# A change to a kernel

A Trainium2 kernel in raw Bass. Each change is traced through the code before it is run; then its result is given, and at the end why.

## The inputs

From the reference program:

~~~python
D_MODEL = 1024
BATCH = 1
SEQ = 512
DEPTH = 1
CHUNK = 64
N_META = 16
PAD = CHUNK - N_META
A_KDIM = 128
A_HEADS = D_MODEL // A_KDIM
A_FDIM = A_HEADS * A_KDIM
A_WIDTH = D_MODEL // 2
A_VDIM = A_WIDTH // A_HEADS
POOL_WINDOWS = (2, 4, 8, 16)
B_GROUPS = 4
B_WIDTH = D_MODEL // 2
B_GDIM = B_WIDTH // B_GROUPS
N_BRANCH = 2
SPLITS = (A_FDIM, 2 * A_FDIM, 2 * A_FDIM + A_WIDTH, 2 * A_FDIM + 2 * A_WIDTH,
          2 * A_FDIM + 2 * A_WIDTH + B_WIDTH, 2 * A_FDIM + 2 * A_WIDTH + B_WIDTH + D_MODEL)
IN_COLS = 2 * A_FDIM + 2 * A_WIDTH + B_WIDTH + N_BRANCH * D_MODEL
D_FF = ((8 * D_MODEL // 3 + 127) // 128) * 128
CONV_W = 3
EPS = 1e-6
BLOCK_Q = 128
RMS_EPS = 1e-6
MLA_HEADS = 16
MLA_Q_RANK = 256
MLA_KV_RANK = 128
MLA_NOPE_DIM = 64
MLA_ROPE_DIM = 32
MLA_V_DIM = 64
MLA_WIDTH = MLA_HEADS * MLA_V_DIM
MLA_SCALE = 1.0 / math.sqrt(MLA_NOPE_DIM + MLA_ROPE_DIM)
ROPE_THETA = 10000.0
FOX_HEADS = 16
FOX_HEAD_DIM = 64
FOX_WIDTH = FOX_HEADS * FOX_HEAD_DIM
def setup_inputs(seed=0):
    out = dict(first_inputs(seed))
    for name, value in second_inputs(seed + 1).items():
        if name != "x":
            out[name + "_2"] = value
    return out
def setup_inputs(seed=0):
    import zlib
    import numpy as np
    out = dict(_drawn_inputs(seed))
    spreads = {}
    factors = {'b_f': 8.0, 'conv_b': 7.901}
    for name, (base, spread) in spreads.items():
        noise = np.random.default_rng([zlib.crc32(name.encode()), seed]).standard_normal(out[name].shape)
        drawn = base * np.exp(spread * noise) if base else spread * noise
        out[name] = __import__('jax').numpy.asarray(drawn.astype(out[name].dtype))
    for name, factor in factors.items():
        out[name] = (out[name] * factor).astype(out[name].dtype)
    return out
~~~

## The kernel

This version passes the check below. Parts that the changes do not touch are left out, as marked.

~~~python
from contextlib import ExitStack
import numpy as np
import concourse.bass as bass
from concourse import mybir
F32 = mybir.dt.float32
F32R = mybir.dt.float32r
BF16 = mybir.dt.bfloat16
U8 = mybir.dt.uint8
ALU = mybir.AluOpType
ACT = mybir.ActivationFunctionType
AX = mybir.AxisListType
P = 128
D = 1024
KT = D // P
NM = 16
SEQ = 512
T = NM + SEQ
HALF = T // 2
# ... lines 19 to 21 left out
D_FF = 2816
FT = D_FF // P
# ... lines 24 to 32 left out
QW = NOPE + ROPE
DV = 64
QB = SEQ // P
# ... lines 36 to 41 left out
ROWS = {}
for _name, _n in (("norm1", 8), ("lb0", 8), ("lb1", 8), ("bf", 8), ("head", 4), ("pscale", 4), ("norm2", 8),
                  ("final", 8), ("pre", 8), ("qn", 2), ("kvn", 1)):
    ROWS[_name] = (sum(n for _, n in ROWS.values()), _n)
# ... lines 46 to 76 left out
        self.unit, self.col, self.kt, self.x, self.k0 = unit, col, kt, x, k0
        self.mode, self.slot, self.first, self.last, self.name = mode, slot, first, last, name
class Plan:
    def __init__(self):
        self.units = []
        self.pieces = []
# ... lines 83 to 85 left out
        self.slot, self.before = [], []
        self.last, self.next_slot = {}, 0
    def unit(self, parts, kt, cols, own_place=False):
# ... lines 89 to 98 left out
    def piece(self, name, unit, col, kt, x, mode="full", slot=0, k0=0, first=True, last=True):
# ... lines 100 to 106 left out
    pl = Plan()
# ... lines 108 to 129 left out
    pl.pool_unit = pl.unit([("w_pool", 0, 0, 512, 0)], 1, 512, own_place=True)
# ... lines 131 to 177 left out
    pl.ukv = pl.unit([("w_ukv_2", 0, 0, 2048, 0)], 1, 2048)
    pl.uq = [pl.unit([("w_uq", 0)], 2, 1024)]
    pl.next_slot = 1 - pl.next_slot
# ... lines 181 to 213 left out
def build_program(nc: bass.Bass, a, out):
    pl = make_plan()
    NU = len(pl.units)
    ctx = ExitStack()
    with ctx:
        def at(name, shape, dt, offset):
            size = int(np.prod(shape[1:])) * {F32: 4, F32R: 4, BF16: 2, U8: 1}[dt]
            return nc.alloc_sbuf_tensor_at(name, shape, dt, offset=offset), offset + size
        def sem(name):
            return ctx.enter_context(nc.semaphore(name))
# ... lines 224 to 234 left out
        prm, o = at("prm", [P, 256], F32, o)
        ident, o = at("ident", [P, P], F32, o)
        ones, o = at("ones", [P, P], F32, o)
# ... lines 238 to 240 left out
        small, o = at("small", [P, 128], F32, o)
# ... lines 242 to 244 left out
        A = (o + 31) // 32 * 32
        B = A + KT * T * 4
        C = B + 2 * KT * T * 4
        hT, _ = at("hT", [P, KT, T], F32, A)
        mix, _ = at("mix", [P, KT, T], F32, A)
        omla, _ = at("omla", [P, KT, SEQ], F32, A)
        zhi, e = at("zhi", [P, KT, T], F32R, B)
        zlo, _ = at("zlo", [P, KT, T], F32R, e)
# ... lines 253 to 270 left out
        AVOFF = e
# ... lines 272 to 293 left out
        assert e2 + 4 * T * 4 <= B
        ga2, _ = at("ga2", [P, 4, T], F32, C)
        ga = lambda k: pin[:, k, 0:T] if k < 4 else ga2[:, k - 4, :]
        oahi, e2 = at("oahi", [P, 4, T], F32R, C + 10240)
        oalo, e2 = at("oalo", [P, 4, T], F32R, e2)
        hT2, _ = at("hT2", [P, KT, T], F32, AVOFF)
        ghi, e = at("ghi", [P, FT, SEQ], F32R, C)
        glo, e = at("glo", [P, FT, SEQ], F32R, e)
        ub = [at(f"ub{i}", [P, T], F32, e + i * T * 4)[0] for i in range(2)]
        e += 2 * T * 4
        cb = [at(f"cb{i}", [P, SEQ], F32, e + i * SEQ * 4)[0] for i in range(2)]
        e += 2 * SEQ * 4
# ... lines 306 to 316 stand in the diff
        Pm = [at(f"Pm{i}", [P, 1344], F32, e + i * 1344 * 4)[0] for i in range(2)]
        e += 2 * 1344 * 4
        PT = [at(f"PT{i}", [P, 14 * P], F32, e + i * 14 * P * 4)[0] for i in range(2)]
        e += 2 * 14 * P * 4
        cqhi, e = at("cqhi", [P, 2, T], F32R, e)
        cqlo, e = at("cqlo", [P, 2, T], F32R, e)
        ckhi, e = at("ckhi", [P, T], F32R, e)
        cklo, e = at("cklo", [P, T], F32R, e)
        qh = [at(f"qh{i}", [P, SEQ], F32, e + i * SEQ * 4)[0] for i in range(2)]
        e += 2 * SEQ * 4
# ... lines 327 to 331 left out
        fgt, _ = at("fgt", [64, 2, T], F32, YOFF)
        assert e <= N0, (e, N0)
        yhi, e = at("yhi", [P, KT, SEQ], F32R, YOFF)
        ylo, e = at("ylo", [P, KT, SEQ], F32R, e)
        MIXOFF = e
        mix2, e = at("mix2", [P, KT, SEQ], F32, e)
        fq, e = at("fq", [P, 2, SEQ], F32, e)
        fk, e = at("fk", [P, 2, T], F32, e)
        assert e <= C + 95616, e - C
        mtok, _ = at("mtok", [P, QB, D], F32, C + 16384)
        fjunk, _ = at("fjunk", [P, 4, QB, 256], F32, YOFF)
        gpost, _ = at("gpost", [P, D], F32, C + 32768)
        PS = ctx.enter_context(nc.psum_tensor("PS", [P, 8, 512], F32))
# ... lines 345 to 351 stand in the diff
        w_landed = [sem(f"w_landed{i}") for i in range(2)]
        w_split = sem("w_split")
        pe_mark = sem("pe_mark")
        acc_free = [sem(f"acc_free{i}") for i in range(2)]
        act_step, dve_step = sem("act_step"), sem("dve_step")
        x_in, prm_in, const_in, late_in = sem("x_in"), sem("prm_in"), sem("const_in"), sem("late_in")
        const_ready, prm_turned, prm_ready = sem("const_ready"), sem("prm_turned"), sem("prm_ready")
        x_turned, h_copied = sem("x_turned"), sem("h_copied")
        lb_sub, lb_exp, lb_ready = sem("lb_sub"), sem("lb_exp"), sem("lb_ready")
        v_turned, v_copied = sem("v_turned"), sem("v_copied")
        f_ready, ln_ready, a_ready = sem("f_ready"), sem("ln_ready"), sem("a_ready")
        sub_ready, exp_ready, mul_ready = sem("sub_ready"), sem("exp_ready"), sem("mul_ready")
        qd_exp, qd_ready = sem("qd_exp"), sem("qd_ready")
        kd_turned, kdt_ready, upd_done, s_ready = sem("kd_turned"), sem("kdt_ready"), sem("upd_done"), sem("s_ready")
        sc_done, sc_copied, c0_copied = sem("sc_done"), sem("sc_copied"), sem("c0_copied")
        o_done, o_copied = sem("o_done"), sem("o_copied")
        pd_ready, obhi_ready = sem("pd_ready"), sem("obhi_ready")
        osq, ossd, orn, on_ready, oahi_ready, oa_ready = (sem("osq"), sem("ossd"), sem("orn"), sem("on_ready"),
                                                          sem("oahi_ready"), sem("oa_ready"))
        spilled, h_back = sem("spilled"), sem("h_back")
        mix_ready, mix2_ready = sem("mix_ready"), sem("mix2_ready")
        mixhi_ready, mixz_ready = sem("mixhi_ready"), sem("mixz_ready")
        c_ready, silu_ready, ghi_ready, g_ready = sem("c_ready"), sem("silu_ready"), sem("ghi_ready"), sem("g_ready")
        h1_ready, meta_turned, h1_meta = sem("h1_ready"), sem("meta_turned"), sem("h1_meta")
        ht_turned, ht_copied = sem("ht_turned"), sem("ht_copied")
        fl_ready, fl_abs, cum_ready, kr_ready = sem("fl_ready"), sem("fl_abs"), sem("cum_ready"), sem("kr_ready")
        xv_turned, xv_copied = sem("xv_turned"), sem("xv_copied")
        ysilu, ygt, yhi_r, y_ready = sem("ysilu"), sem("ygt"), sem("yhi_r"), sem("y_ready")
        fmixhi, fmix = sem("fmixhi"), sem("fmix")
        fin_sq, fin_sum, fin_rstd, fin_out, out_done = sem("fin_sq"), sem("fin_sum"), sem("fin_rstd"), sem("fin_out"), sem("out_done")
        class Norm:
            def __init__(self, name, src, K, n, width, sqb, ztb, rbb, gain, dst, lhs=None):
# ... lines 384 to 398 stand in the diff
        class Attn:
            def __init__(self, name):
                self.s_done, self.m_ready = sem(name + "s_done"), sem(name + "m_ready")
                self.p_exp, self.p_ready = sem(name + "p_exp"), sem(name + "p_ready")
                self.g_turned, self.pt_a, self.pt_v = sem(name + "g_turned"), sem(name + "pt_a"), sem(name + "pt_v")
                self.o_done, self.o_ready = sem(name + "o_done"), sem(name + "o_ready")
        mla, fox = Attn("mla_"), Attn("fox_")
        hspill = nc.dram_tensor("hspill", [P, KT * T], F32, kind="Internal").ap()
        def acc_full(name, rows=slice(0, P)):
            s = 2 * pl.tile[name][0]
            return PS[rows, s:s + 2, 0:HALF]
        def acc_real(name, rows=slice(0, P), n=SEQ):
            return PS[rows, 2 * pl.tile[name][0], 0:n]
        def halves(t):
            return t.rearrange("p (a b) -> p a b", a=2)
        def tile_done(eng, name):
            eng.wait_ge(pe_mark, pl.tile[name][1])
        def tile_free(ins, name):
            ins.then_inc(acc_free[pl.tile[name][0]], 1)
        def tile_freed(eng, name):
            slot, _, uses = pl.tile[name]
            eng.wait_ge(acc_free[slot], uses + 1)
# ... lines 421 to 450 left out
        ATT_OFF = [0, 144, 416, 816]
        ATT_N = [144, 272, 400, 528]
# ... lines 453 to 461 left out
        def _(sp):
            for i in range(QB):
                sp.dma_start(xt[:, i, :], a["x"][0, P * i:P * (i + 1), :]).then_inc(x_in, 16)
            sp.dma_start(xm[:, :], a["meta_tokens"]).then_inc(x_in, 16)
# ... lines 466 to 469 left out
            def load(u):
                parts, kt, cols = pl.units[u]
                s = u % 2
                if u >= 2:
                    sp.wait_ge(w_split, 2 * (u - 1))
                for part in parts:
                    if part[0] == "w_uq":
                        src = a["w_uq_2"][0].rearrange("(k p) (h c) -> p k h c", p=P, c=QW)
                        dst = raw[s][:, :].rearrange("p (k h c) -> p k h c", k=2, h=8)
                        hs = slice(part[1], part[1] + 8)
                        for k in range(2):
                            for d0, s0, n in ((0, 0, QW), (96, NOPE + 16, 16), (112, NOPE, 16)):
                                sp.dma_start(dst[:, k, :, d0:d0 + n], src[:, k, hs, s0:s0 + n])\
# ... lines 483 to 486 left out
                    if name == "w_pool":
                        src = a["w_pool"][0].rearrange("g c d -> c g d")
                        dst = raw[s][:, 0:512].rearrange("p (g d) -> p g d", g=4)
                    else:
                        src = dram(name)[row0:row0 + kt * P, col0:col0 + n].rearrange("(k p) c -> p k c", p=P)
                        dst = raw[s][:, 0:kt * cols].rearrange("p (k c) -> p k c", k=kt)[:, :, d0:d0 + n]
                    sp.dma_start(dst, src).then_inc(w_landed[s], 16)
# ... lines 494 to 500 stand in the diff
                if u == spill_at:
                    sp.wait_ge(norm1.z_ready, KT)
                    sp.dma_start(hspill, hT[:, :, :].rearrange("p k t -> p (k t)")).then_inc(spilled, 16)
                if u == back_at:
                    sp.wait_ge(oa_ready, 4)
                    sp.wait_ge(spilled, 16)
                    sp.dma_start(hT2[:, :, :].rearrange("p k t -> p (k t)"), hspill).then_inc(h_back, 16)
                if u == gpost_at:
# ... lines 509 to 516 stand in the diff
                sp.dma_start(out[0, P * i:P * (i + 1), :], mtok[:, i, :]).then_inc(out_done, 16)
            sp.wait_ge(out_done, 16 * QB)
        @block.gpsimd
        def _(pool):
            nc.gpsimd.memset(ident[:, :], 0.0).then_inc(const_ready, 1)
            nc.gpsimd.memset(ones[:, :], 1.0).then_inc(const_ready, 1)
            nc.gpsimd.memset(pair1[:, :], 0.0).then_inc(const_ready, 1)
            pool.wait_ge(const_ready, 3)
            nc.gpsimd.affine_select(out=ident[:, :], in_=ident[:, :], compare_op=ALU.not_equal, fill=1.0,
# ... lines 526 to 549 left out
        def _(pe):
            mm, tr = nc.tensor.matmul, nc.tensor.transpose
            X = {"z": (zhi, zlo), "ob": (obhi, oblo), "oa": (oahi, oalo), "g": (ghi, glo), "cq": (cqhi, cqlo),
                 "y": (yhi, ylo), "mx": (zhi, zlo)}
            at_piece = [0]
            def gemm_pair(names, x_wait):
                parts = [gemm_steps(name) for name in names]
                for k in range(KT):
                    pe.wait_ge(x_wait, k + 1)
                    ends = [step(k) for step in parts]
                for ins in ends:
                    ins.then_inc(pe_mark, 1)
# ... lines 562 to 569 left out
            def gemm_steps(name):
# ... lines 571 to 575 left out
                pe.wait_ge(w_split, 2 * p.unit + 2)
                slot, _, uses = pl.tile[name]
                if p.first and uses:
                    pe.wait_ge(acc_free[slot], uses)
                W = [t[:, 0:kt * cols].rearrange("p (k c) -> p k c", k=kt)
                     for t in ((wphi, wplo) if p.x == "pd" else (hi[s], lo[s]))]
                def step(k):
                    for w, x in ((0, 0), (0, 1), (1, 0)):
                        first = p.first and k == 0 and w == 0 and x == 0
                        last = p.last and k == p.kt - 1 and w == 1
                        if p.mode == "values":
                            t0, _ = chunk(p.k0)
                            lhs = (ckhi, cklo)[x][:, t0:t0 + P]
# ... lines 589 to 591 left out
                        elif p.mode == "tokens":
                            lhs = X["mx"][x][:, k, P * p.k0:P * p.k0 + P]
                            outs = [(PS[:, 2 * slot, 0:256], lhs, W[w][:, k, :])]
                        else:
                            lhs = W[w][:, k, p.col:p.col + P]
                            if p.x == "pd":
                                xs = (pdhi, pdlo)[x][p.k0 % 2][:, :]
                            elif p.x == "ckv":
                                xs = (ckhi, cklo)[x][:, :]
                            else:
                                xs = X[p.x][x][:, p.k0 + k, :]
                            if p.mode == "full":
                                outs = [(PS[:, 2 * slot + b, 0:HALF], lhs, xs[:, HALF * b:HALF * (b + 1)])
                                        for b in range(2)]
                            else:
                                t0 = NM if p.mode == "real" and p.x != "g" else 0
                                outs = [(PS[:, 2 * slot, :], lhs, xs[:, t0:t0 + SEQ])]
                        for o_, l_, r_ in outs:
                            ins = mm(o_, l_, r_, start=first, stop=last)
# ... lines 611 to 616 stand in the diff
                        ins = mm(PS[:, 6 + b, 0:HALF], lhs[:, :], n.sqb[k % 2][:, HALF * b:HALF * (b + 1)],
                                 start=k == 0, stop=k == n.K - 1)
                    ins.then_inc(n.sq_used, 1)
            pe.wait_ge(const_ready, 6)
            pe.wait_ge(x_in, 16 * (QB + 1))
            for k in range(KT):
                ins = tr(PS[:, 5, NM * k:NM * (k + 1)], xm[:, P * k:P * (k + 1)], ident[0:NM, 0:NM])
# ... lines 624 to 632 left out
            tr(PS[:, 4, P:P + NROW2], prow[0:NROW2, 1, :], ident[0:NROW2, 0:NROW2]).then_inc(prm_turned, 1)
# ... lines 634 to 644 left out
            def rec_step(p, i):
                b = 9 * p
                if i == 0:
                    pe.wait_ge(mul_ready, 8 * p + 1)
                    e = E[b % 2]
                    for hh in range(2):
# ... lines 651 to 655 left out
                        else:
                            pe.wait_ge(norm1.rb_ready, 1)
# ... lines 658 to 719 left out
                for c in range(5):
# ... lines 721 to 729 left out
                    for hh in range(2):
                        h = 2 * p + hh
                        sc = sc0[:, hh, :] if c == 0 else scT[:, 4 * hh + c - 1, :]
                        dst = PS[64 * hh:64 * hh + 64, bank, 0:n]
# ... lines 734 to 772 left out
            stats(norm2, ones)
            for j in range(FT // 2):
                if j == 0:
                    gemm_pair([("u", 0), ("u", 1)], norm2.z_ready)
                else:
                    for m in range(2):
                        gemm(("u", 2 * j + m))
                for m in range(2):
                    gemm(("vv", 2 * j + m))
            pe.wait_ge(g_ready, FT)
            for j in range(4):
# ... lines 784 to 796 stand in the diff
                        pe.wait_ge(ht_copied, r - 1)
                    for k in range(4):
# ... lines 799 to 806 stand in the diff
            stats(normq, ones)
            gemm(("kpe", 0))
            pe.wait_ge(normq.rb_ready, 1)
            stats(normk, ones)
            turn_h(4, 5)
            gemm(("kpe", 1))
            turn_h(6, 7)
            pe.wait_ge(ht_copied, 8)
            for i in range(5):
                for j in range(2):
                    gemm(("mv", i, j), normk.z_ready if i + j == 0 else None)
# ... lines 818 to 935 left out
        def _(act):
            A_ = nc.scalar.activation
            steps = [0]
            def tick(ins):
                steps[0] += 1
                ins.then_inc(act_step, 1)
            def settle():
                act.wait_ge(act_step, steps[0])
            for name, half, dst in ROW_LOADS:
                src = a[name]
                flat = {1: "(t p) -> t p", 2: "l (t p) -> (l t) p", 3: "l w (t p) -> (l w t) p"}[len(src.shape)]
                r0, n = ROWS[dst]
                n = 16 if name == "lb_logits" else n
                r0 -= P * half
                act.dma_start(prow[r0:r0 + n, half, :], src.rearrange(flat, p=P)).then_inc(prm_in, 16)
            act.dma_start(cstage[:, 0:P], a["c_causal"]).then_inc(const_in, 16)
            act.dma_start(cstage[:, P:P + HEADS], a["c_pick"]).then_inc(const_in, 16)
            act.dma_start(cstage[:, P + HEADS:], a["c_level"]).then_inc(const_in, 16)
            act.dma_start(inv_n[:, :], a["c_inv"]).then_inc(const_in, 16)
            with nc.allow_non_contiguous_dma(reason="sixteen biases, one for each of sixteen partitions"):
# ... lines 956 to 966 stand in the diff
            def norm_hi(n, k):
                act.wait_ge(n.zt_ready, k + 1)
                A_(n.dst(k)[0], n.ztb[k % 2][:, :], ACT.Copy).then_inc(n.zhi_ready, 1)
            for k in range(KT):
                act.wait_ge(h_copied, k + 2)
                norm_sq(norm1, k)
            act.wait_ge(lb_sub, 1)
            A_(lbe, lbt, ACT.Exp).then_inc(lb_exp, 1)
            norm_rb(norm1)
            for k in range(KT):
                norm_hi(norm1, k)
            def rec_step(p, i):
                b = 9 * p
                def level_exp(x):
# ... lines 981 to 983 left out
                    A_(v, v, ACT.Exp).then_inc(exp_ready, 1)
# ... lines 985 to 992 left out
                elif i == 7:
                    act.wait_ge(sc_done, 8 * p + 6)
                    A_(E[(b + 8) % 2][:, :, :], av[p % 2][:, :, :], ACT.Exp).then_inc(qd_exp, 1)
                elif i == 9:
                    for c in range(5):
                        t0, n = chunk(c)
                        act.wait_ge(o_done, 5 * p + c + 1)
                        A_(oT[:, p, t0:t0 + n], PS[:, 6 + c % 2, 0:n], ACT.Copy).then_inc(o_copied, 1)
            def rec_after(p):
                act.wait_ge(sub_ready, 8 * p + 2)
                t = E[(9 * p + 1) % 2][:, :, :]
                A_(t, t, ACT.Exp).then_inc(exp_ready, 1)
# ... lines 1005 to 1009 left out
            for name, hooks in order:
# ... lines 1011 to 1017 left out
                src = acc_full(name)
# ... lines 1019 to 1026 left out
                elif kind == "f":
# ... lines 1028 to 1032 left out
                    A_(t, t, ACT.Ln).then_inc(ln_ready, 1)
                elif kind == "og":
                    tile_free(A_(halves(og[:, h, :]), src, ACT.Silu), name)
                elif kind == "pool":
                    A_(halves(obhi[:, h, :]), src, ACT.Copy, scale=col("pscale", h)).then_inc(obhi_ready, 1)
                elif kind == "g":
# ... lines 1039 to 1042 left out
                    dst = mix[:, name[2], :] if h == 0 else ga(name[2])
# ... lines 1044 to 1049 left out
            for t in range(2):
                A_(E[0][:, t, :], oT[:, t, :], ACT.Square).then_inc(osq, 1)
            for t in range(4):
# ... lines 1053 to 1057 left out
                A_(E[1][:, t % 2, :], E[1][:, t % 2, :], ACT.Exp, scale=-0.5).then_inc(orn, 1)
                act.wait_ge(on_ready, t + 1)
                A_(oahi[:, t, :], oT[:, t, :], ACT.Copy).then_inc(oahi_ready, 1)
                if t < 2:
                    A_(E[0][:, t, :], oT[:, t + 2, :], ACT.Square).then_inc(osq, 1)
# ... lines 1063 to 1065 left out
            for k in range(KT):
                act.wait_ge(mix_ready, k + 1)
                A_(zhi[:, k, :], mix[:, k, :], ACT.Copy).then_inc(mixhi_ready, 1)
# ... lines 1069 to 1072 left out
            for k in range(KT):
                norm_hi(norm2, k)
            for j in range(FT // 2):
                for k in (2 * j, 2 * j + 1):
                    tile_done(act, ("u", k))
                    if k >= 2:
                        act.wait_ge(c_ready, k - 1)
                    tile_free(A_(halves(ub[k % 2][:, :]), acc_full(("u", k)), ACT.Copy), ("u", k))
                for k in (2 * j, 2 * j + 1):
                    act.wait_ge(c_ready, k + 1)
                    A_(cb[k % 2][:, :], cb[k % 2][:, :], ACT.Silu).then_inc(silu_ready, 1)
                for k in (2 * j, 2 * j + 1):
                    tile_freed(act, ("vv", k))
# ... lines 1086 to 1100 stand in the diff
                    A_(htok[:, r // 2, SEQ * (r % 2):SEQ * (r % 2 + 1)], PS[:, 4 + r % 2, :], ACT.Copy)\
                        .then_inc(ht_copied, 1)
            def compressed(k, name):
                tile_done(act, name)
                tile_free(A_(halves(cqT[:, k, :]), acc_full(name), ACT.Copy), name)
# ... lines 1106 to 1111 stand in the diff
            norm_rb(normq)
            norm_sq(normk, 0)
            act.wait_ge(normq.zt_ready, 2)
            norm_rb(normk)
            for k in range(2):
                norm_hi(normq, k)
            norm_hi(normk, 0)
            h_out(4, 5)
            tile_done(act, ("kpe", 0))
            f0, f1 = fgt[0:HEADS, 0, :], fgt[0:HEADS, 1, :]
            A_(halves(f0), acc_full(("kpe", 0), slice(0, HEADS)), ACT.Identity, bias=fbias[0:HEADS, :])\
# ... lines 1123 to 1128 left out
            A_(f1, f1, ACT.Ln, bias=ones[0:HEADS, 0:1]).then_inc(fl_abs, 1)
# ... lines 1130 to 1135 left out
            def attention(A, project, between):
                for h in range(HEADS + 2):
                    project(h)
                    for i in range(4):
                        if h < HEADS:
# ... lines 1141 to 1144 left out
                            dst = Pm[h % 2][:, ATT_OFF[i]:ATT_OFF[i] + ATT_N[i]]
                            dst = halves(dst) if i == 3 else dst
                            A_(dst, s_view(i), ACT.Exp, bias=negmax[:, s:s + 1],
                               accum_out=rowsum[:, s:s + 1]).then_inc(A.p_exp, 1)
                        if h >= 2 and i == 0:
                            x, r = h - 2, 64 * (h % 2)
                            act.wait_ge(A.o_done, x + 1)
                            A_(omla[r:r + 64, x // 2, :], PS[r:r + 64, 7, :], ACT.Copy).then_inc(A.o_ready, 1)
# ... lines 1153 to 1170 left out
            def gated(kind, A, b):
                act.wait_ge(A.o_ready, HEADS)
                for k in range(KT):
# ... lines 1174 to 1178 left out
                    A_(yhi[:, k, :], nzt[k % 2][:, 0:SEQ], ACT.Copy).then_inc(yhi_r, 1)
# ... lines 1180 to 1212 left out
            for k in range(KT):
                act.wait_ge(mix2_ready, k + 1)
                A_(zhi[:, k, 0:SEQ], mix2[:, k, :], ACT.Copy).then_inc(fmixhi, 1)
# ... lines 1216 to 1222 left out
            tick(A_(ssum, ssum, ACT.Ln, scale=1.0 / D, bias=epst))
            settle()
            A_(ssum, ssum, ACT.Exp, scale=-0.5).then_inc(fin_rstd, 1)
        @block.vector
        def _(dve):
            V = nc.vector
            steps = [0]
            def tick(ins):
                steps[0] += 1
# ... lines 1232 to 1237 stand in the diff
            tick(V.memset(scT[:, :, :], 0.0))
            tick(V.memset(sc0[:, :, :], 0.0))
            settle()
            for c in range(5):
                tick(V.memset(rmask[:, chunk(c)[0]:chunk(c)[0] + 1], 0.0))
            dve.wait_ge(x_turned, 1)
            V.tensor_copy(hT[:, :, 0:NM], PS[:, 5, 0:P].rearrange("p (k t) -> p k t", k=KT)).then_inc(h_copied, 1)
# ... lines 1245 to 1250 stand in the diff
            settle()
            l0, l1 = prm[:, 8:16], prm[:, 16:24]
            tick(V.tensor_tensor(lb, l0, l1, ALU.max))
            settle()
            tick(V.tensor_tensor(lbt[:, 0:8], l0, lb, ALU.subtract))
            V.tensor_tensor(lbt[:, 8:16], l1, lb, ALU.subtract).then_inc(lb_sub, 1)
            dve.wait_ge(lb_exp, 1)
            tick(V.tensor_tensor(omlb, lbe[:, 0:8], lbe[:, 8:16], ALU.add))
            settle()
            tick(V.reciprocal(omlb, omlb))
            settle()
# ... lines 1262 to 1273 left out
            def norm_zt(n, k):
                if k == 0:
                    dve.wait_ge(n.rb_ready, 1)
                V.scalar_tensor_tensor(out=n.ztb[k % 2][:, :], in0=n.src(k), scalar=col(n.gain, k),
                                       in1=n.rbb[:, :], op0=ALU.mult, op1=ALU.mult).then_inc(n.zt_ready, 1)
            def norm_lo(n, k):
                dve.wait_ge(n.zhi_ready, k + 1)
                h_, l_ = n.dst(k)
                V.tensor_tensor(l_, n.ztb[k % 2][:, :], h_.bitcast(F32), ALU.subtract).then_inc(n.z_ready, 1)
            def norm_split(n):
                for k in range(n.K + 1):
                    if k < n.K:
                        if k >= 2:
                            dve.wait_ge(n.z_ready, k - 1)
                        norm_zt(n, k)
                    if k >= 1:
                        norm_lo(n, k - 1)
            norm_split(norm1)
            def values_out(j, turned, copied, dst):
                dve.wait_ge(turned, j + 1)
                V.tensor_copy(dst[0:NM, 0, P * j:P * (j + 1)], PS[0:NM, 5, 0:P]).then_inc(copied, 1)
                V.tensor_copy(dst[:, 1:5, P * j:P * (j + 1)], PS[:, 4, :].rearrange("p (c f) -> p c f", c=4))\
                 .then_inc(copied, 1)
            def rec_step(p, i):
# ... lines 1298 to 1312 left out
                def sub(x):
                    free(x)
                    t = E[(b + x) % 2]
                    if x == 0:
# ... lines 1317 to 1320 left out
                        V.tensor_tensor(sv(t), sv(ac)[:, :, :, CH - 1:CH].broadcast_to([P, 2, 3, CH]), sv(ac),
                                        ALU.subtract).then_inc(sub_ready, 1)
                        return
                    tl, tr_, _, shape = level_views(t, x - 1)
                    al, ar, mid, _ = level_views(ac, x - 1)
                    tick(V.tensor_tensor(tl, mid.broadcast_to(shape), al, ALU.subtract))
                    V.tensor_tensor(tr_, ar, mid.broadcast_to(shape), ALU.subtract).then_inc(sub_ready, 1)
                def mul(x):
                    dve.wait_ge(exp_ready, 8 * p + x + 1)
                    t = E[(b + x) % 2]
                    if x == 0:
                        V.tensor_tensor(t[:, :, 0:400], t[:, :, 0:400], kk[:, :, 0:400], ALU.mult).then_inc(mul_ready, 1)
                        return
                    tl, tr_, _, _ = level_views(t, x - 1)
# ... lines 1335 to 1337 left out
                    V.tensor_tensor(tl, tl, kl, ALU.mult).then_inc(mul_ready, 1)
# ... lines 1339 to 1366 left out
                def state(c):
# ... lines 1368 to 1372 left out
                    for hh in range(2):
                        ins = V.scalar_tensor_tensor(out=Sc[:, hh, c, :], in0=Sc[:, hh, c - 1, :], scalar=el[:, hh, c:c + 1],
# ... lines 1375 to 1392 left out
                elif i == 9:
# ... lines 1394 to 1396 left out
                    V.tensor_tensor(t[:, :, :], t[:, :, :], q[:, :, :], ALU.mult).then_inc(qd_ready, 1)
# ... lines 1398 to 1415 left out
            def pool_prep(g):
                W_, w = T + PADC, POOL_WINDOWS[g]
                tile_freed(dve, ("pin", g))
                src = pin[:, g, :]
                cur = src
                for s in range(g + 1):
                    d = 1 << s
                    dst = pp[s % 2]
# ... lines 1424 to 1426 left out
                dst = pp[(g + 1) % 2]
# ... lines 1428 to 1446 left out
            for idx, (name, hooks) in enumerate(order):
# ... lines 1448 to 1455 left out
                if kind == "f":
# ... lines 1457 to 1462 left out
                    V.tensor_scalar(k_, f, -1.0, 1.0, ALU.mult, ALU.add).then_inc(f_ready, 1)
                    dve.wait_ge(ln_ready, h + 1)
                    V.tensor_tensor_scan(f, rmask[:, :], f, 0.0, ALU.mult, ALU.add).then_inc(a_ready, 1)
# ... lines 1466 to 1474 left out
            for t in range(4):
# ... lines 1476 to 1483 left out
                V.tensor_tensor(oT[:, t, :], oT[:, t, :], og[:, t, :], ALU.mult).then_inc(on_ready, 1)
# ... lines 1485 to 1487 left out
            for k in range(KT):
# ... lines 1489 to 1493 left out
                tile_free(V.tensor_tensor(halves(tmp[k % 2][:, :]), acc_full(n), halves(ga(k)), ALU.mult), n)
                tile_freed(dve, n)
                V.tensor_tensor(mix[:, k, :], mix[:, k, :], tmp[k % 2][:, :], ALU.add).then_inc(mix_ready, 1)
            for k in range(KT):
                dve.wait_ge(mixhi_ready, k + 1)
                dve.wait_ge(mix_ready, k + 1)
                V.tensor_tensor(zlo[:, k, :], mix[:, k, :], zhi[:, k, :].bitcast(F32), ALU.subtract)\
                 .then_inc(mixz_ready, 1)
            dve.wait_ge(h_back, 16)
            dve.wait_ge(mixz_ready, KT)
            for k in range(KT):
# ... lines 1505 to 1510 stand in the diff
            for j in range(FT // 2):
                for k in (2 * j, 2 * j + 1):
                    tile_freed(dve, ("u", k))
                    u, c = ub[k % 2], cb[k % 2][:, :]
                    if k >= 2:
                        tile_freed(dve, ("vv", k - 2))
                    tick(V.tensor_scalar(c, u[:, NM:T], col("convw", 2 * FT + k), col("convb", k), ALU.mult, ALU.add))
                    settle()
                    tick(V.scalar_tensor_tensor(out=c, in0=u[:, NM - 1:T - 1], scalar=col("convw", FT + k), in1=c,
                                                op0=ALU.mult, op1=ALU.add))
                    settle()
                    V.scalar_tensor_tensor(out=c, in0=u[:, NM - 2:T - 2], scalar=col("convw", k), in1=c,
                                           op0=ALU.mult, op1=ALU.add).then_inc(c_ready, 1)
                for k in (2 * j, 2 * j + 1):
                    n = ("vv", k)
                    tile_done(dve, n)
                    dve.wait_ge(silu_ready, k + 1)
                    if k >= 2:
                        dve.wait_ge(g_ready, k - 1)
                    tile_free(V.tensor_tensor(gt[k % 2][:, :], acc_real(n), cb[k % 2][:, :], ALU.mult), n)
                for k in (2 * j, 2 * j + 1):
# ... lines 1532 to 1552 stand in the diff
            dve.wait_ge(late_in, 32)
            r_ = slice(64, P)
            t1, t2 = PT[0][r_, 0:T], PT[0][r_, T:2 * T]
            dve.wait_ge(fl_ready, 1)
            tile_done(dve, ("kpe", 1))
            tile_free(V.tensor_tensor(halves(t1), acc_full(("kpe", 0), r_), halves(trig[r_, 1, :]), ALU.mult), ("kpe", 0))
            tile_free(V.tensor_tensor(halves(t2), acc_full(("kpe", 1), r_), halves(trig[r_, 2, :]), ALU.mult), ("kpe", 1))
            tile_freed(dve, ("kpe", 0))
            tile_freed(dve, ("kpe", 1))
            tick(V.tensor_tensor(kh[0][r_, :], t1, t2, ALU.add))
            V.tensor_tensor(kh[1][r_, :], t1, t2, ALU.add).then_inc(kr_ready, 1)
# ... lines 1564 to 1576 left out
            V.tensor_tensor(nch[32:32 + HEADS, :], f0, nch[0:HEADS, :].bitcast(F32), ALU.subtract).then_inc(cum_ready, 1)
# ... lines 1578 to 1620 left out
            def gated(kind, A, b):
                dve.wait_ge(A.o_ready, HEADS)
                for k in range(KT):
# ... lines 1624 to 1626 left out
                    V.tensor_tensor(nzt[k % 2][:, 0:SEQ], omla[:, k, :], nsq[k % 2][:, 0:SEQ], ALU.mult).then_inc(ygt, 1)
# ... lines 1628 to 1630 left out
            def gates(b):
                for k in range(KT):
# ... lines 1633 to 1635 left out
                    dst = mix2[:, k, :] if b == 0 else nzt[k % 2][:, 0:SEQ]
# ... lines 1637 to 1656 left out
            dve.wait_ge(late_in, 48)
# ... lines 1658 to 1665 left out
            V.tensor_reduce(ssum, fsum.rearrange("p (i j) -> p i j", i=4), AX.X, ALU.add).then_inc(fin_sum, 1)
            dve.wait_ge(fin_rstd, 1)
            for i in range(QB):
                V.scalar_tensor_tensor(out=mtok[:, i, :], in0=mtok[:, i, :], scalar=ssum[:, i:i + 1],
                                       in1=htok[:, i, :], op0=ALU.mult, op1=ALU.add).then_inc(fin_out, 1)
# ... lines 1671 to 1686 left out
~~~

## The check

Each version is built for the chip and then run in the instruction-level simulator with its race detector on. The run must end, and the outputs must be finite and agree with the reference within bounds. A version can fail by a data race, a semaphore race, a deadlock, NaN or inf, wrong values, a read of memory that it has not written, or a refusal by the build. The simulator fills memory that was never written with NaN and refuses most reads of bytes that still belong to an earlier tile.

## Change 1, to the kernel above

~~~diff
--- before.py
+++ after.py
@@ -306,11 +306,25 @@
         gt = [at(f"gt{i}", [P, SEQ], F32, e + i * SEQ * 4)[0] for i in range(2)]
         e += 2 * SEQ * 4
         assert e <= nc.sbuf_usable_end, e
+        e = C + 2 * FT * SEQ * 4
+        qa = [at(f"qa{i}", [P, SEQ], F32, e + i * SEQ * 4)[0] for i in range(2)]
+        qb = [at(f"qb{i}", [P, SEQ], F32, e + (2 + i) * SEQ * 4)[0] for i in range(2)]
+        e += 4 * SEQ * 4
+        suma, e = at("suma", [P, SEQ], F32, e)
+        sumb, e = at("sumb", [P, SEQ], F32, e)
+        xm2, e = at("xm2", [NM, D], F32, e)
+        sqm, e = at("sqm", [P, KT, NM], F32, e)
+        zm, e = at("zm", [P, KT, NM], F32, e)
+        rm, e = at("rm", [P, NM], F32, e)
+        assert e <= nc.sbuf_usable_end, e
         N0 = C + 97728
         nsq = [at(f"nsq{i}", [P, T], F32, N0 + i * T * 4)[0] for i in range(2)]
         nzt = [at(f"nzt{i}", [P, T], F32, N0 + (2 + i) * T * 4)[0] for i in range(2)]
         nrb, e = at("nrb", [P, T], F32, N0 + 4 * T * 4)
         assert e <= nc.sbuf_usable_end, e
+        r1, _ = at("r1", [P, SEQ], F32, N0)
+        r1l, _ = at("r1l", [P, SEQ], F32, N0 + T * 4)
+        r2t, _ = at("r2t", [P, SEQ], F32, N0 + 2 * T * 4)
         htok, e = at("htok", [P, QB, D], F32, C)
         vtok, e = at("vtok", [P, 5, D], F32, e)
         YOFF = e
@@ -345,7 +359,7 @@
         el = small[:, 0:8].rearrange("p (h c) -> p h c", h=2)
         lb, omlb, lbe, epst, fbias = small[:, 8:16], small[:, 16:24], small[:, 24:40], small[:, 40:41], small[:, 41:42]
         negmax, rowsum, rinv, ssum, lbt = small[:, 48:56], small[:, 56:64], small[:, 64:68], small[:, 72:76], small[:, 80:96]
-        fsum = small[:, 96:112]
+        fsum, g12 = small[:, 96:112], small[:, 112:120]
         def col(name, k):
             r = ROWS[name][0]
             return prm[:, r + k:r + k + 1]
@@ -384,15 +398,20 @@
                 self.src, self.K, self.n, self.width = src, K, n, width
                 self.sqb, self.ztb, self.rbb, self.gain, self.dst = sqb, ztb, rbb, gain, dst
                 self.lhs = lhs
-                self.sq_ready, self.sq_used = sem(name + "_sq"), sem(name + "_sqd")
+                self.sq_ready, self.sq_used, self.added = sem(name + "_sq"), sem(name + "_sqd"), sem(name + "_add")
+                self.summed = K == KT
                 self.rb_ready, self.zt_ready = sem(name + "_rb"), sem(name + "_zt")
                 self.zhi_ready, self.z_ready = sem(name + "_zhi"), sem(name + "_z")
         zpair = lambda k: (zhi[:, k, :], zlo[:, k, :])
         h_src = lambda k: hT[:, k, :]
         norm1 = Norm("n1", h_src, KT, T, D, sq, zt, rb, "norm1", zpair)
         norm2 = Norm("n2", h_src, KT, T, D, nsq, nzt, nrb, "norm2", zpair)
-        normf = Norm("nf", h_src, KT, T, D, nsq, nzt, nrb, "final", None)
-        normp = Norm("np", h_src, KT, T, D, nsq, nzt, nrb, "pre", zpair)
+        fsq, fadd, fsum_done, fm_sq, fm_done, fm_rb, fm_z, fm_hi = (
+            sem("fsq"), sem("fadd"), sem("fsum_done"), sem("fm_sq"), sem("fm_done"), sem("fm_rb"), sem("fm_z"),
+            sem("fm_hi"))
+        r1sq, r2in, r2log, r1_log, r1_ready, rz_ready = (sem("r1sq"), sem("r2in"), sem("r2log"), sem("r1_log"),
+                                                          sem("r1_ready"), sem("rz_ready"))
+        h1_z, h1_hi, h1_lo = sem("h1_z"), sem("h1_hi"), sem("h1_lo")
         normq = Norm("nq", lambda k: cqT[:, k, :], 2, T, 256, nsq, nzt, nrb, "qn",
                      lambda k: (cqhi[:, k, :], cqlo[:, k, :]))
         normk = Norm("nk", lambda k: cqT[:, 2, :], 1, T, 128, nsq, nzt, nrb, "kvn", lambda k: (ckhi[:, :], cklo[:, :]))
@@ -494,7 +513,8 @@
                     landed[s] += 16
             spill_at = 3
             back_at = next(p.unit for p in pl.pieces if p.name == ("y", 1, 0))
-            meta_at = next(p.unit for p in pl.pieces if p.name == ("dn", 6)) + 2
+            meta_at = next(p.unit for p in pl.pieces if p.name == ("dn", 0)) + 1
+            trig_at = next(p.unit for p in pl.pieces if p.name == ("dn", 6)) + 2
             gpost_at = next(p.unit for p in pl.pieces if p.name == ("hy", 1, 6))
             for u in range(NU):
                 load(u)
@@ -509,8 +529,11 @@
                     sp.wait_ge(fox.o_done, HEADS)
                     sp.dma_start(gpost[:, :], a["post_norm_g_2"].broadcast_to([P, D])).then_inc(late_in, 16)
                 if u == meta_at:
+                    sp.wait_ge(norm2.z_ready, KT)
+                    sp.wait_ge(g_ready, FT)
+                    sp.dma_start(xm2[:, :], a["meta_tokens_2"]).then_inc(late_in, 16)
+                if u == trig_at:
                     sp.wait_ge(pe_mark, pl.tile[("dn", 7)][1])
-                    sp.dma_start(mtok[0:NM, 0, :], a["meta_tokens_2"]).then_inc(late_in, 16)
                     sp.dma_start(trig[:, :, :], a["c_trig"]).then_inc(late_in, 16)
             for i in range(QB):
                 sp.wait_ge(fin_out, i + 1)
@@ -611,6 +634,13 @@
                     return ins
                 return step
             def stats(n, lhs):
+                if n.summed:
+                    pe.wait_ge(n.added, n.K - 1)
+                    for b in range(2):
+                        ins = mm(PS[:, 6 + b, 0:HALF], lhs[:, :], n.rbb[:, HALF * b:HALF * (b + 1)],
+                                 start=True, stop=True)
+                    ins.then_inc(n.sq_used, 1)
+                    return
                 for k in range(n.K):
                     pe.wait_ge(n.sq_ready, k + 1)
                     for b in range(2):
@@ -784,13 +814,20 @@
                 for i in range(3):
                     for m in range(2):
                         gemm(("dn", 2 * j + m))
-            stats(normf, ones)
-            pe.wait_ge(late_in, 32)
-            pe.wait_ge(h1_ready, KT)
-            for k in range(KT):
-                ins = tr(PS[:, 5, NM * k:NM * (k + 1)], mtok[0:NM, 0, P * k:P * (k + 1)], ident[0:NM, 0:NM])
-            ins.then_inc(meta_turned, 1)
-            stats(normp, ones)
+                if j == 0:
+                    pe.wait_ge(late_in, 16)
+                    for k in range(KT):
+                        ins = tr(PS[:, 5, NM * k:NM * (k + 1)], xm2[:, P * k:P * (k + 1)], ident[0:NM, 0:NM])
+                    ins.then_inc(meta_turned, 1)
+                if j == 1:
+                    pe.wait_ge(fm_sq, 1)
+                    mm(PS[:, 4, 0:P], ones[:, :], sqm[:, :, :].rearrange("p k t -> p (k t)"), start=True, stop=True)\
+                        .then_inc(fm_done, 1)
+            pe.wait_ge(fadd, 2 * (KT - 1))
+            mm(PS[:, 6, :], ones[:, :], suma[:, :], start=True, stop=True).then_inc(fsum_done, 1)
+            mm(PS[:, 7, :], ones[:, :], sumb[:, :], start=True, stop=True).then_inc(fsum_done, 1)
+            tile_freed(pe, ("dn", 6))
+            tile_freed(pe, ("dn", 7))
             def turn_h(*rs):
                 for r in rs:
                     if r >= 2:
@@ -799,8 +836,9 @@
                         ins = tr(PS[:, 4 + r % 2, P * k:P * (k + 1)],
                                  hT[:, 4 * (r % 2) + k, NM + P * (r // 2):NM + P * (r // 2 + 1)], ident[:, :])
                     ins.then_inc(ht_turned, 1)
-            gemm_pair([("cq", 0), ("cq", 1)], normp.z_ready)
-            pe.wait_ge(h1_meta, 1)
+            pe.wait_ge(fm_z, 2)
+            gemm_pair([("cq", 0), ("cq", 1)], h1_lo)
+            pe.wait_ge(h1_ready, KT)
             turn_h(0, 1)
             turn_h(2, 3)
             gemm(("ckv", 0))
@@ -956,11 +994,17 @@
                 act.dma_start(fbias[0:HEADS, :], a["fox_forget_b_2"].rearrange("l (h o) -> (l h) o", o=1))\
                    .then_inc(const_in, 16)
             def norm_sq(n, k):
-                if k >= 2:
+                dst = n.sqb[k % 2]
+                if n.summed:
+                    if k == 0:
+                        dst = n.rbb
+                    elif k >= 3:
+                        act.wait_ge(n.added, k - 2)
+                elif k >= 2:
                     act.wait_ge(n.sq_used, k - 1)
-                A_(n.sqb[k % 2][:, :], n.src(k), ACT.Square).then_inc(n.sq_ready, 1)
+                A_(dst[:, :], n.src(k), ACT.Square).then_inc(n.sq_ready, 1)
             def norm_rb(n):
-                act.wait_ge(n.sq_used, n.K)
+                act.wait_ge(n.sq_used, 1 if n.summed else n.K)
                 tick(A_(halves(n.rbb[:, :]), PS[:, 6:8, 0:HALF], ACT.Ln, scale=1.0 / n.width, bias=epst))
                 settle()
                 A_(n.rbb[:, :], n.rbb[:, :], ACT.Exp, scale=-0.5).then_inc(n.rb_ready, 1)
@@ -1086,15 +1130,33 @@
                     A_(ghi[:, k, :], gt[k % 2][:, :], ACT.Copy).then_inc(ghi_ready, 1)
             for k in range(KT):
                 tile_freed(act, ("dn", k))
-                norm_sq(normf, k)
-            norm_rb(normf)
-            act.wait_ge(h1_meta, 1)
-            for k in range(KT):
-                act.wait_ge(h1_ready, k + 1)
-                norm_sq(normp, k)
-            norm_rb(normp)
-            for k in range(KT):
-                norm_hi(normp, k)
+                if k >= 3:
+                    act.wait_ge(fadd, 2 * (k - 2))
+                A_((qa[k % 2] if k else suma)[:, :], hT[:, k, NM:T], ACT.Square).then_inc(fsq, 1)
+                A_((qb[k % 2] if k else sumb)[:, :], hT[:, k, NM:T], ACT.Square, scale=col("final", k)).then_inc(fsq, 1)
+                if k == 2:
+                    act.wait_ge(h1_meta, 1)
+                    A_(sqm[:, :, :], hT[:, :, 0:NM], ACT.Square).then_inc(fm_sq, 1)
+                if k == 4:
+                    act.wait_ge(fm_done, 2)
+                    tick(A_(rm[:, :], rm[:, :], ACT.Ln, scale=1.0 / D, bias=epst))
+                    settle()
+                    A_(rm[:, :], rm[:, :], ACT.Exp, scale=-0.5).then_inc(fm_rb, 1)
+                if k == 5:
+                    act.wait_ge(fm_z, 1)
+                    A_(zhi[:, :, 0:NM], zm[:, :, :], ACT.Copy).then_inc(fm_hi, 1)
+            act.wait_ge(fsum_done, 1)
+            A_(r1l[:, :], PS[:, 6, :], ACT.Ln, scale=1.0 / D, bias=epst).then_inc(r1_log, 1)
+            act.wait_ge(r1_log, 1)
+            A_(r2t[:, :], r1l[:, :], ACT.Exp, scale=-1.0).then_inc(r1sq, 1)
+            act.wait_ge(r2in, 1)
+            A_(r2t[:, :], r2t[:, :], ACT.Ln, scale=1.0 / D, bias=epst).then_inc(r2log, 1)
+            act.wait_ge(r2in, 2)
+            A_(nrb[:, NM:T], r2t[:, :], ACT.Exp, scale=-0.5).then_inc(rz_ready, 1)
+            A_(r1[:, :], r1l[:, :], ACT.Exp, scale=-0.5).then_inc(r1_ready, 1)
+            for k in range(KT):
+                act.wait_ge(h1_z, k + 1)
+                A_(zhi[:, k, NM:T], nzt[k % 2][:, NM:T], ACT.Copy).then_inc(h1_hi, 1)
             def h_out(*rs):
                 for r in rs:
                     act.wait_ge(ht_turned, r + 1)
@@ -1106,6 +1168,7 @@
                 tile_freed(act, name)
             for k in range(2):
                 compressed(k, ("cq", k))
+                act.wait_ge(h1_ready, KT)
                 norm_sq(normq, k)
                 h_out(2 * k, 2 * k + 1)
             compressed(2, ("ckv", 0))
@@ -1232,6 +1295,12 @@
                 ins.then_inc(dve_step, 1)
             def settle():
                 dve.wait_ge(dve_step, steps[0])
+            def norm_add(n, k):
+                if k:
+                    dve.wait_ge(n.sq_ready, k + 1)
+                    if k > 1:
+                        dve.wait_ge(n.added, k - 1)
+                    V.tensor_tensor(n.rbb[:, :], n.rbb[:, :], n.sqb[k % 2][:, :], ALU.add).then_inc(n.added, 1)
             tick(V.memset(epst, EPS))
             tick(V.memset(rmask[:, :], 1.0))
             tick(V.memset(pin[:, :, 0:PADC], 0.0))
@@ -1245,6 +1314,9 @@
             for k in range(KT):
                 dve.wait_ge(x_turned, k + 2)
                 V.tensor_copy(hT[:, k, NM:T], PS[:, k % 4, :]).then_inc(h_copied, 1)
+                if k:
+                    norm_add(norm1, k - 1)
+            norm_add(norm1, KT - 1)
             dve.wait_ge(prm_turned, 1)
             tick(V.tensor_copy(prm[:, 0:NROW1], PS[:, 4, 0:NROW1]))
             tick(V.tensor_copy(prm[:, P:P + NROW2], PS[:, 4, P:P + NROW2]))
@@ -1505,6 +1577,9 @@
                 n = ("out", k)
                 tile_done(dve, n)
                 tile_free(V.tensor_tensor(halves(hT[:, k, :]), acc_full(n), halves(hT2[:, k, :]), ALU.add), n)
+                if k:
+                    norm_add(norm2, k - 1)
+            norm_add(norm2, KT - 1)
             for k in (6, 7):
                 tile_freed(dve, ("out", k))
             norm_split(norm2)
@@ -1532,21 +1607,64 @@
                     dve.wait_ge(ghi_ready, k + 1)
                     V.tensor_tensor(glo[:, k, :], gt[k % 2][:, :], ghi[:, k, :].bitcast(F32), ALU.subtract)\
                      .then_inc(g_ready, 1)
-            for k in range(KT):
-                n = ("dn", k)
-                tile_done(dve, n)
-                tile_free(V.tensor_tensor(hT[:, k, NM:T], acc_real(n), hT[:, k, NM:T], ALU.add), n)
-            for k in (6, 7):
-                tile_freed(dve, ("dn", k))
-            dve.wait_ge(normf.rb_ready, 1)
-            for k in range(KT):
-                V.scalar_tensor_tensor(out=hT[:, k, :], in0=hT[:, k, :], scalar=col("final", k), in1=nrb[:, :],
+            tick(V.tensor_tensor(g12, prm[:, ROWS["final"][0]:ROWS["final"][0] + KT],
+                                 prm[:, ROWS["pre"][0]:ROWS["pre"][0] + KT], ALU.mult))
+            def sums_add(k):
+                for x, (sq_, acc) in enumerate(((qa, suma), (qb, sumb))):
+                    dve.wait_ge(fsq, 2 * k + x + 1)
+                    if k > 1:
+                        dve.wait_ge(fadd, 2 * (k - 2) + x + 1)
+                    V.tensor_tensor(acc[:, :], acc[:, :], sq_[k % 2][:, :], ALU.add).then_inc(fadd, 1)
+            for j in range(4):
+                for k in (2 * j, 2 * j + 1):
+                    n = ("dn", k)
+                    tile_done(dve, n)
+                    tile_free(V.tensor_tensor(hT[:, k, NM:T], acc_real(n), hT[:, k, NM:T], ALU.add), n)
+                for k in (2 * j, 2 * j + 1):
+                    if k:
+                        sums_add(k)
+                if j == 0:
+                    dve.wait_ge(meta_turned, 1)
+                    V.tensor_copy(hT[:, :, 0:NM], PS[:, 5, 0:P].rearrange("p (k t) -> p k t", k=KT))\
+                     .then_inc(h1_meta, 1)
+                    dve.wait_ge(h1_meta, 1)
+                if j == 1:
+                    dve.wait_ge(fm_done, 1)
+                    V.tensor_reduce(rm[:, :], PS[:, 4, 0:P].rearrange("p (k t) -> p t k", k=KT), AX.X, ALU.add)\
+                     .then_inc(fm_done, 1)
+                if j == 2:
+                    dve.wait_ge(fm_rb, 1)
+                    tick(V.tensor_tensor(zm[:, :, :], hT[:, :, 0:NM], rm[:, :].unsqueeze(1).broadcast_to([P, KT, NM]),
+                                         ALU.mult))
+                    settle()
+                    p0 = ROWS["pre"][0]
+                    V.tensor_tensor(zm[:, :, :], zm[:, :, :], prm[:, p0:p0 + KT].unsqueeze(2).broadcast_to([P, KT, NM]),
+                                    ALU.mult).then_inc(fm_z, 1)
+                    dve.wait_ge(fm_hi, 1)
+                    V.tensor_tensor(zlo[:, :, 0:NM], zm[:, :, :], zhi[:, :, 0:NM].bitcast(F32), ALU.subtract)\
+                     .then_inc(fm_z, 1)
+            dve.wait_ge(fsum_done, 2)
+            dve.wait_ge(r1sq, 1)
+            V.tensor_tensor(r2t[:, :], PS[:, 7, :], r2t[:, :], ALU.mult).then_inc(r2in, 1)
+            dve.wait_ge(r2log, 1)
+            V.tensor_tensor(r2t[:, :], r2t[:, :], r1l[:, :], ALU.add).then_inc(r2in, 1)
+            dve.wait_ge(rz_ready, 1)
+            for k in range(KT + 1):
+                if k < KT:
+                    if k == 0:
+                        settle()
+                    if k >= 2:
+                        dve.wait_ge(h1_lo, k - 1)
+                    V.scalar_tensor_tensor(out=nzt[k % 2][:, NM:T], in0=hT[:, k, NM:T], scalar=g12[:, k:k + 1],
+                                           in1=nrb[:, NM:T], op0=ALU.mult, op1=ALU.mult).then_inc(h1_z, 1)
+                if k:
+                    dve.wait_ge(h1_hi, k)
+                    V.tensor_tensor(zlo[:, k - 1, NM:T], nzt[(k - 1) % 2][:, NM:T], zhi[:, k - 1, NM:T].bitcast(F32),
+                                    ALU.subtract).then_inc(h1_lo, 1)
+            dve.wait_ge(r1_ready, 1)
+            for k in range(KT):
+                V.scalar_tensor_tensor(out=hT[:, k, NM:T], in0=hT[:, k, NM:T], scalar=col("final", k), in1=r1[:, :],
                                        op0=ALU.mult, op1=ALU.mult).then_inc(h1_ready, 1)
-            dve.wait_ge(h1_ready, KT)
-            dve.wait_ge(meta_turned, 1)
-            V.tensor_copy(hT[:, :, 0:NM], PS[:, 5, 0:P].rearrange("p (k t) -> p k t", k=KT)).then_inc(h1_meta, 1)
-            dve.wait_ge(h1_meta, 1)
-            norm_split(normp)
             norm_split(normq)
             dve.wait_ge(normq.z_ready, 2)
             norm_split(normk)
~~~

### Trace

1. Hunks in order.
   - Buffers: adds `qa`, `qb`, `suma`, `sumb`, `xm2`, `sqm`, `zm`, `rm` from C + 2·FT·SEQ·4, and `r1`, `r1l`, `r2t` over N0.
   - `g12` takes columns 112..119 of `small`.
   - `Norm` gains `added` and `summed`. `normf` and `normp` go, and new semaphores come (`fsq`, `fadd`, `fsum_done`, `fm_*`, `r1*`, `r2*`, `h1_*`).
   - SP: `xm2` loads at `meta_at`, `trig` at `trig_at`.
   - PE: `stats` does one pair of matmuls when summed. The meta turn goes to bank 5, the meta sum to bank 4 and the two row sums to banks 6 and 7. The `cq` pair waits on `h1_lo`.
   - ACT: `norm_sq` and `norm_rb` change. The dn loop writes squares, then come the r1 and r2 logs and exps, and `compressed` is followed by a wait on `h1_ready`.
   - DVE: `norm_add`, `sums_add`, the meta steps, the r2 steps, then z and h1.

2. Summed norms. ACT k=0 writes `rbb`, k=1 `sqb[1]`, k=2 `sqb[0]`; k=3 rewrites `sqb[1]` after `added` ≥ 1, and k=7 after ≥ 5. DVE `norm_add(1)` waits `sq_ready` 2, and `norm_add(2)` waits `sq_ready` 3 and `added` 1. The last add makes `added` 7, and PE waits `n.K - 1` = 7. `sq_used` becomes 1 and `norm_rb` waits 1. The Ln over `rbb` follows both matmuls, since the increment sits on the second; the Trainium skill says matmuls complete in program order. The counts close.

3. Can the SP wait at `meta_at` hang? It waits `g_ready` FT after loading unit dn0+1. The u and vv units are all loaded earlier, so `g_ready` reaches 22. PE asks `late_in` 16 only after the dn 0/1 pieces, and the load of their third unit follows the wait. `trig` is issued only after `pe_mark` of dn 7, so it cannot supply the 16. This closes.

4. The dn loop. ACT k=0 raises `fsq` to 2, k=1 to 4. DVE `sums_add(1)` waits 3 and 4, making `fadd` 2. ACT k=3 overwrites `qa[1]` after `fadd` ≥ 2, the adds of k=1; k=7 waits 10, the adds of k=5. `sums_add(7)` waits `fsq` 15 and 16, and `fadd` ends at 14, which PE awaits as 2·7. These balance.

5. Meta chain. PE raises `meta_turned` after j=0; DVE copies and raises `h1_meta`; ACT at k=2 writes `sqm`; PE at j=1 sums into bank 4, `fm_done` 1; DVE reduces, `fm_done` 2; ACT at k=4 takes the log and exp; DVE at j=2 writes `zm`, `fm_z` 1; ACT at k=5 copies, `fm_hi`; DVE writes `zlo`, `fm_z` 2. DVE's `sums_add(5)` before the `fm_rb` wait needs ACT k=5 squares, which precede ACT's own `fm_z` wait. No cycle.

6. Byte offsets relative to C. 2·22·512·4 = 90112.
   - `qa` 90112–94208, `qb` 94208–98304.
   - `suma` 98304–100352, `sumb` 100352–102400.
   - `xm2` 102400–106496, `sqm` –107008, `zm` –107520, `rm` –107584.
   - N0 = 97728 with T·4 = 2112: `r1` 97728–99776, `r1l` 99840–101888, `r2t` 101952–104000, `nzt[1]` 104064–106176, `nrb` 106176–108288.
   - The highest end, 108288, is `nrb`'s old end, so space is unaffected.

7. Does `xm2` overwrite live bytes? It covers the tail of `gt[1]` (to 102528), `nzt` and part of `nrb`. `norm2.z_ready` KT and `g_ready` FT cover those readers. `suma` over `cb[1]` and `gt[0]` is covered by PE's `g_ready` wait, the dn 0 mark and `tile_freed`. Both close.

8. Does writing `nrb[:, NM:T]` (106240 up) hit live `xm2`, `sqm`, `zm` or `rm`? ACT waits `r2in` 2, and DVE reaches that after its `zm` reads; PE's `sqm` and `xm2` reads were awaited through `fm_done` and `meta_turned`. Covered.

9. What do `r1l` and `r2t` overwrite? `r1l` 99840–101888 takes the end of `suma` and 100352–101888 of `sumb`. `r2t` takes 101952–102400 of `sumb`. Their last readers are PE's
   `mm(PS[:, 6, :], ones[:, :], suma[:, :], ...).then_inc(fsum_done, 1)` and
   `mm(PS[:, 7, :], ones[:, :], sumb[:, :], ...).then_inc(fsum_done, 1)`.
   Is the second ordered before ACT's write? ACT does `act.wait_ge(fsum_done, 1)` and then `A_(r1l[:, :], PS[:, 6, :], ACT.Ln, ...)`. The value 1 is met when the first matmul completes. The second matmul, streaming 512 columns of `sumb`, may then be running or not started.

10. Does anything else hold ACT back? Its earlier waits in the dn loop (the dn frees, `fadd`, `h1_meta`, `fm_done`, its own `settle()` and `fm_z`) are all before the row sums. Next it waits `r1_log`, its own. Only DVE waits `fsum_done` 2, before `r2in`, and ACT has by then written `r1l` and, through `r1sq`, `r2t`. So ACT's writes to `r1l` and `r2t` are unordered against PE's read of `sumb`. The overlap is 1536 bytes per partition for `r1l` and 448 for `r2t`. The overlap with `suma` is covered by the value 1; `sumb` is not.

11. The remaining overlay. `r1` over `suma` is written after `r2in` 2, hence after `fsum_done` 2. `nzt[0]` over `r2t`: DVE waits `rz_ready`, after ACT's last `r2t` read. `r1l`'s last read by ACT precedes `r1_ready`. Bank 7, read by DVE, is rewritten by `stats(normq)` after `norm_sq`, which waits `h1_ready`. Bank 6 and 7 reads are on different banks.

12. The `trig` DMA waits only dn 7's mark while `qa` and `qb` are still in use for k=6 and 7. Its offset is in left-out lines, so nothing is concluded from it.

13. Weighing. Semaphore counts, the meta chain and the summed norms hold, and no cycle shows. The wait of 1 on `fsum_done` lets the Ln write into bytes the second matmul reads, on every schedule unordered. Its values may come out wrong on a chip too, but the race detector should report the SBUF conflict first. The forecast is a data race.

Verdict before the run: it fails with a data race (chance of passing: 4 in 100).

### Result

The version read memory that it had not written, or went out of bounds.

~~~text
RuntimeError: Attempt to read data for sbuf tensor sumb_125 (id: 82) accessed memory that's potentially conflicting with
  - r1l_136 (line 221, 
~~~

## Trying a fix

Steps 9 and 10 found it: the cut message names `sumb`, read by PE's second sum, against `r1l`, written by ACT after `fsum_done` 1. The repair needs both reads finished. Step 12 left the offset of the `trig` load open, so it waits for `fadd` too.

~~~diff
--- before.py
+++ after.py
@@ -535,4 +535,5 @@
                 if u == trig_at:
                     sp.wait_ge(pe_mark, pl.tile[("dn", 7)][1])
+                    sp.wait_ge(fadd, 2 * (KT - 1))
                     sp.dma_start(trig[:, :, :], a["c_trig"]).then_inc(late_in, 16)
             for i in range(QB):
@@ -1146,5 +1147,5 @@
                     act.wait_ge(fm_z, 1)
                     A_(zhi[:, :, 0:NM], zm[:, :, :], ACT.Copy).then_inc(fm_hi, 1)
-            act.wait_ge(fsum_done, 1)
+            act.wait_ge(fsum_done, 2)
             A_(r1l[:, :], PS[:, 6, :], ACT.Ln, scale=1.0 / D, bias=epst).then_inc(r1_log, 1)
             act.wait_ge(r1_log, 1)
~~~

Value 2 comes with PE's second sum, so `r1l` and then `r2t` are written after both reads. PE's two sums need nothing from ACT after that wait. `fadd` reaches 14 without `trig`, so SP's added wait closes no cycle, and it covers the last reads of `qa` and `qb`. No count or buffer changes. What remains is a fault that the early stop hid, perhaps in an overlay at left-out offsets or in the values. Chance of passing: 85 in 100.

The patched version passed the check.

The run confirms that with `fsum_done` at 2 the refused read is gone and nothing else fails; the patched version was not run on a chip. That line cures the fault and gives up the overlap of ACT's Ln of bank 6 with PE's second sum. The `fadd` wait before `trig` guesses at left-out offsets, was never tested alone and may be more order than needed. Placing `r1l` and `r2t` clear of `sumb` would be another place to mend.

## Why change 1 failed

The rule for the failure is the checker's: it refuses most reads of bytes that another tensor's write has taken. The missing order is in the code. Before the change, `norm_rb` waited for all `n.K` counts of `sq_used`, and its Ln wrote `nrb`, which no matmul of the sums read. On a chip the bytes stay unordered (not run): the Trainium skill's architecture page calls unsynchronised concurrent access a real hazard, so the sums in bank 7 could be wrong.

The trace in hindsight. The cause was reached: steps 9 and 10 hold the pair, the value 1 and the overlap, and the 1536 and 448 bytes recount correctly. The wrong part is in step 13: "the race detector should report the SBUF conflict first". It assumed without a check that the race detector speaks before the memory check.

The statement of the check says that the simulator refuses most reads of bytes that still belong to an earlier tile, and the message shows that this refusal was raised for the read of `sumb` over `r1l`. The first matmul alone releases the Ln, so a write of `r1l` ahead of the read of `sumb` was a possible order, and in this run that read was refused, with no race report printed.

Step 13 treats wrong values on a chip only as a possibility, which stands. Step 12's open point about `trig` was no finding. The patched version adds a wait there, so its pass does not settle that point.

To carry over. When new scratch is laid over a buffer that another engine still reads, compare the byte ranges with the exact semaphore value awaited. If the unordered write can land before the read, a refused read under the other tensor's name may be reported in place of a data race.
